# A change to a kernel

A Trainium2 kernel in raw Bass. Each change is traced through the code before it is run; then its result is given, and at the end why.

## The inputs

From the reference program:

~~~python
D_MODEL = 1024
BATCH = 1
SEQ = 256
DEPTH = 1
DEC_BATCH = 8
DEC_SEQ = 16
PAST_LEN = 256
CHUNK = 64
META = 16
HEAD_DIM = 64
MIX_WIDTH = D_MODEL
FOX_WIDTH = MIX_WIDTH // 2
FOX_HEADS = FOX_WIDTH // HEAD_DIM
DIFF_WIDTH = MIX_WIDTH - FOX_WIDTH
DIFF_HEADS = DIFF_WIDTH // (2 * HEAD_DIM)
N_IN = 3 * FOX_WIDTH + FOX_HEADS + 3 * DIFF_WIDTH
SPLITS = [int(i) for i in np.cumsum([FOX_WIDTH, FOX_WIDTH, FOX_WIDTH, FOX_HEADS, DIFF_WIDTH, DIFF_WIDTH, DIFF_WIDTH])[:-1]]
ROPE_THETA = 10000.0
Q_BLOCK = 128
N_EXPERTS = 32
TOP_K = 4
D_FF = D_MODEL
SWIGLU_LIMIT = 7.0
SWIGLU_ALPHA = 1.702
MOE_BLOCK = 128
RMS_EPS = 1e-6
FORGET_BIAS_INIT = 3.0
GAIN_NOISE = 0.01
LAMBDA_STD = 0.1
ROUTER_BIAS_STD = 0.01
BIAS_STD = 0.01
kernel_name = 'fox_diff_hybrid_stream_step'
F32 = jnp.float32
_drawn_inputs = setup_inputs
def setup_inputs(seed: int = 0) -> dict:
    key = jax.random.key(seed)
    ks = iter(jax.random.split(key, 32))
    def normal(shape, scale=1.0):
        return scale * jax.random.normal(next(ks), shape, F32)
    def gain(shape):
        return 1.0 + GAIN_NOISE * normal(shape)
    return {
        'x_prompt': normal((BATCH, SEQ, D_MODEL)),
        'x_sample': normal((DEC_BATCH, DEC_SEQ, D_MODEL)),
        'cache_fox_k': normal((DEPTH, DEC_BATCH, PAST_LEN, FOX_HEADS, HEAD_DIM)),
        'cache_fox_v': normal((DEPTH, DEC_BATCH, PAST_LEN, FOX_HEADS, HEAD_DIM)),
        'cache_fox_logf': jax.nn.log_sigmoid(FORGET_BIAS_INIT + normal((DEPTH, DEC_BATCH, PAST_LEN, FOX_HEADS))),
        'cache_diff_k': normal((DEPTH, DEC_BATCH, PAST_LEN, DIFF_HEADS, 2 * HEAD_DIM)),
        'cache_diff_v': normal((DEPTH, DEC_BATCH, PAST_LEN, DIFF_HEADS, 2 * HEAD_DIM)),
        'meta_tokens': normal((META, D_MODEL)),
        'attn_norm': gain((DEPTH, D_MODEL)),
        'w_in': normal((DEPTH, D_MODEL, N_IN), D_MODEL ** -0.5),
        'b_forget': FORGET_BIAS_INIT + normal((DEPTH, FOX_HEADS), 0.1),
        'fox_q_norm': gain((DEPTH, HEAD_DIM)),
        'fox_k_norm': gain((DEPTH, HEAD_DIM)),
        'diff_q_norm': gain((DEPTH, HEAD_DIM)),
        'diff_k_norm': gain((DEPTH, HEAD_DIM)),
        'lambda_q1': normal((DEPTH, HEAD_DIM), LAMBDA_STD),
        'lambda_k1': normal((DEPTH, HEAD_DIM), LAMBDA_STD),
        'lambda_q2': normal((DEPTH, HEAD_DIM), LAMBDA_STD),
        'lambda_k2': normal((DEPTH, HEAD_DIM), LAMBDA_STD),
        'diff_out_norm': gain((DEPTH, 2 * HEAD_DIM)),
        'w_out': normal((DEPTH, MIX_WIDTH, D_MODEL), MIX_WIDTH ** -0.5),
        'ffn_norm': gain((DEPTH, D_MODEL)),
        'w_router': normal((DEPTH, D_MODEL, N_EXPERTS), D_MODEL ** -0.5),
        'b_router': normal((DEPTH, N_EXPERTS), ROUTER_BIAS_STD),
        'w_gate_up': normal((DEPTH, N_EXPERTS, D_MODEL, 2 * D_FF), D_MODEL ** -0.5),
        'b_gate_up': normal((DEPTH, N_EXPERTS, 2 * D_FF), BIAS_STD),
        'w_down': normal((DEPTH, N_EXPERTS, D_FF, D_MODEL), D_FF ** -0.5),
        'b_down': normal((DEPTH, N_EXPERTS, D_MODEL), BIAS_STD),
    }
def setup_inputs(seed=0):
    import zlib
    import numpy as np
    out = dict(_drawn_inputs(seed))
    spreads = {}
    factors = {'fox_q_norm': 8.0,
     'fox_k_norm': 5.135,
     'diff_k_norm': 3.351,
     'b_gate_up': 8.0,
     'b_down': 8.0}
    for name, (base, spread) in spreads.items():
        noise = np.random.default_rng([zlib.crc32(name.encode()), seed]).standard_normal(out[name].shape)
        drawn = base * np.exp(spread * noise) if base else spread * noise
        out[name] = __import__('jax').numpy.asarray(drawn.astype(out[name].dtype))
    for name, factor in factors.items():
        out[name] = (out[name] * factor).astype(out[name].dtype)
    return out
~~~

## The kernel

This version passes the check below. Parts that the changes do not touch are left out, as marked.

~~~python
import concourse.bass as bass
from concourse import mybir
from contextlib import ExitStack
F32 = mybir.dt.float32
I32 = mybir.dt.int32
U32 = mybir.dt.uint32
ACT = mybir.ActivationFunctionType
ALU = mybir.AluOpType
AX = mybir.AxisListType
D = 1024
META, SEQ, BATCH_D, NEW, PAST = 16, 256, 8, 16, 256
HD = 64
FOX_H, DIFF_H = 8, 4
W = 512
E, TOPK, FF = 32, 4, 1024
P = 128
# ... lines 17 to 20 left out
TILES = [(0, META), (META, P), (META + P, P), (META + 2 * P, P)]
# ... lines 22 to 24 left out
SLOTS = 64
PAIRS = E // 2
CHUNKS_OVER = 3 * P // SLOTS - 1
# ... lines 28 to 42 left out
    before = ((i[:, None] < i[None, :]) * 1.0).astype(np.float32)
# ... lines 44 to 67 left out
def build(nc, io, out):
    ctx = ExitStack()
    with ctx:
        arena_t = ctx.enter_context(nc.sbuf_tensor("arena", [P, 53200], F32))
        arena = arena_t[:, :]
        psum = ctx.enter_context(nc.psum_tensor("psum", [P, 8 * 512], F32))
        banks = [psum[:, 512 * i:512 * (i + 1)] for i in range(8)]
        def sem(name):
            return ctx.enter_context(nc.semaphore(name))
        def at(off, n):
            return arena[:, off:off + n]
# ... lines 79 to 83 left out
        C = {}
# ... lines 85 to 97 left out
        lf_new = at3(take(64), 8, 8)
        lf = at3(take(32), 4, 8)
# ... lines 100 to 104 left out
        stat = at(take(48), 48)
# ... lines 106 to 110 left out
        a0 = cur
# ... lines 112 to 118 left out
        pT = [at3(a0 + 14560 + 384 * i, 3, 128) for i in range(2)]
        assert a0 + 15328 <= 53200
        t0 = a0 + 11392
# ... lines 122 to 130 left out
        vecs = at(a0 + 2048, 128)
# ... lines 132 to 135 left out
        dsq = at3(a0, 4, SEQ)
        dsq_s = at(a0 + 13696, 512)
        y = at3(a0, 3, D)
        x2n = at3(a0 + 3072, 3, D)
        XT = [at3(a0 + 6144 + 1024 * i, 8, P) for i in range(2)]
        w_rt = at3(a0 + 7168, 8, E)
        XTr = [XT[0], at3(a0 + 8192, 8, P), XT[0]]
        tg, tl, sg, ta = [[at(a0 + 8192 + 512 * j + 256 * i, 256) for i in range(2)] for j in range(4)]
        act = at(a0 + 10240, FF)
        actT = at3(a0 + 11264, 8, P)
        rows = at(a0 + 12288, D)
        bdn_rows = rows
        gT = at(a0 + 13312, 384)
# ... lines 149 to 155 stand in the diff
        M = at3(lf0 + 192, 3, E)
        pRK = [at3(hn0 + 2336 + 16 * i, 3, 2) for i in range(2)]
        pG = [at3(hn0 + 2336 + 16 * i + 8, 3, 2) for i in range(2)]
        pO = at(hn0 + 2368, 1)
        OVI = at(hn0 + 2370, 164).bitcast(I32)
        IDX = at(hn0 + 2536, 8).bitcast(U32)
        own_e = [at(hn0 + 2544 + 128 * i, P) for i in range(2)]
        before = at(hn0 + 2800, P)
        ovf = at(hn0 + 2928, 80)
        ovo = at(hn0 + 3008, 80)
        ovm = at(hn0 + 3088, 16)
        junk2 = act
        ident = C["ident"]
# ... lines 169 to 178 left out
        s_lfc, s_lfn, s_lfout = sem("s_lfc"), sem("s_lfn"), sem("s_lfout")
        s_store = [sem("s_store0"), sem("s_store1")]
        s_vout = sem("s_vout")
        s_xr, s_wrt, s_bdn, s_bgu = sem("s_xr"), sem("s_wrt"), sem("s_bdn"), sem("s_bgu")
        s_bef, bs_ready = sem("s_bef"), sem("bs_ready")
        gates_ready, selg_ready, h_rc = sem("gates_ready"), sem("selg_ready"), sem("h_rc")
# ... lines 185 to 189 left out
        z_done, z_sq, z_ms, z_rt, z_read, z_out, z_copied = [sem(n) for n in
# ... lines 191 to 193 left out
        lg_v, lg_a, lf_ready, lam_v, lam_a, comb_ready = [sem(n) for n in
            ("lg_v", "lg_a", "lf_ready", "lam_v", "lam_a", "comb_ready")]
        kc_T, kc_v, kc_a, kc_g = sem("kc_T"), sem("kc_v"), sem("kc_a"), sem("kc_g")
# ... lines 197 to 199 left out
        o_done, y_added, h_sq, h_ms, h_rt, h_n = [sem(n) for n in ("o_done", "y_added", "h_sq", "h_ms", "h_rt", "h_n")]
        h_T, hT_a, hT_v, logit_done, top_done, gate_done, route_done = [sem(n) for n in
            ("h_T", "hT_a", "hT_v", "logit_done", "top_done", "gate_done", "route_done")]
        rank_done, table_done, g_T, gT_copied, bd_done = [sem(n) for n in
# ... lines 204 to 212 left out
        meta0 = len(units)
        units += [(bi, *BLOCKS[bi][1:], 0) for bi in META_BLOCKS]
        units += [(5, *BLOCKS[5][1:], t) for t in (1, 2, 3)]
        NU = len(units)
        def upto(pred, n):
            return sum(1 for x in units[:n] if pred(x))
# ... lines 219 to 226 left out
        def is_n(x):
# ... lines 228 to 232 left out
        def free_zo(eng, u, o):
            before = o_before(u, o % 2)
            if before:
                i = before[-1]
                if is_n(units[i]):
                    eng.wait_ge(z_T, upto(is_n, i + 1))
                elif units[i][3] == 0:
                    eng.wait_ge(meta_v, 2 * (units[i][2] + 1))
                if stores_on(u, o % 2):
                    eng.wait_ge(s_store[o % 2], 16 * stores_on(u, o % 2))
# ... lines 243 to 246 left out
        def stores_on(u, parity):
            return sum(1 for i in o_before(u, parity) if is_st(units[i]))
# ... lines 249 to 262 left out
        s_unit = {x["s"]: i for i, x in enumerate(att) if x["where"] == "s"}
# ... lines 264 to 306 left out
        def _(sp):
            sp.dma_start(xs[0][0:META], io["meta_tokens"][:, :]).then_inc(s_x[0], 16)
# ... lines 309 to 339 left out
            def load_v3(b):
                for g, name in enumerate(("fox_v_s", "diff_v_s")):
                    sp.dma_start(v3[b % 2][META:META + NEW, g], out[name][0, b].rearrange("i h d -> i (h d)")
# ... lines 343 to 345 left out
            for u, (bi, kind, g, t) in enumerate(units):
                r0, n = TILES[t]
                name = ("fox_", "diff_")[g] + kind
                if kind != "q":
                    dst = (out[name + "_p"][0, 0, r0:r0 + n].rearrange("r h d -> r (h d)") if t < 3 else
                           out[name + "_s"][0].rearrange("b i h d -> (b i) (h d)"))
                if kind == "k":
                    sp.wait_ge(z_out, upto(is_n, u + 1))
                    sp.dma_start(dst, zo[upto(is_o, u) % 2][rows_of(u)]).then_inc(s_store[upto(is_o, u) % 2], 16)
                elif kind == "v":
                    sp.wait_ge(z_copied, u + 1 - upto(is_n, u + 1))
                    src = V[:, t - 1, g] if t in (1, 2) else zo[upto(is_o, u) % 2][rows_of(u)]
                    which = s_vout if t in (1, 2) else s_store[upto(is_o, u) % 2]
                    sp.dma_start(dst, src).then_inc(which, 16)
                if u == 0:
# ... lines 361 to 366 stand in the diff
                        for s in (2 * bi, 2 * bi + 1):
                            sp.dma_start(slot(s).rearrange("p (k n) -> p k n", k=2),
                                         io["w_out"][0, 2 * P * s:2 * P * (s + 1)].rearrange("(k p) n -> p k n", p=P)
# ... lines 370 to 373 left out
            for i in range(2):
                sp.wait_ge(s_store[i], 16 * stores_on(NU, i))
            sp.wait_ge(s_vout, 16 * 4)
# ... lines 377 to 389 stand in the diff
                    load_cache(b, "k")
                if b >= 4:
                    sp.wait_ge(mixed, turn_no[s_unit[2 * (b - 4) + 1]] + 1)
# ... lines 393 to 401 left out
            sp.dma_start(bdn_rows[0:E], io["b_down"][0]).then_inc(s_bdn, 16)
# ... lines 403 to 406 left out
            sp.dma_start(bgu_rows[0:E], io["b_gate_up"][0]).then_inc(s_bgu, 16)
# ... lines 408 to 435 left out
        def _(g_):
            steps = [0]
            def link(ins):
                steps[0] += 1
                ins.then_inc(g_step, 1)
                g_.wait_ge(g_step, steps[0])
            for g in range(2):
                nc.gpsimd.memset(at(a0 + 5248 + 1024 * g, 1024), 0.0).then_inc(zero_ready, 1)
            g_.wait_ge(s_rot, 16)
            for u, (bi, kind, g, t) in enumerate(units):
# ... lines 446 to 455 left out
                g_.wait_ge(z_scaled, upto(is_n, u + 1))
# ... lines 457 to 461 left out
                nc.gpsimd.tensor_tensor(ov[:, :, 1], ov[:, :, 1], bv[:, :, 1], ALU.add).then_inc(z_out, 1)
            g_.wait_ge(zT_copied, upto(is_n, NU))
            g_.wait_ge(s_store[1], 16 * stores_on(NU, 1))
            for s in range(2 * BATCH_D):
                b, g = s // 2, s % 2
                if s < 2:
                    nc.gpsimd.tensor_copy(kTc[g][:, :, PAST:PAST + META], kT[g][:, :, 0:META])
                else:
                    g_.wait_ge(scored, s_unit[s - 2] + 1)
                nc.gpsimd.tensor_copy(kTc[g][:, :, META + PAST:], kT[g][:, :, NKEY_P + NEW * b:NKEY_P + NEW * (b + 1)]
                                      ).then_inc(kc_g, 1)
                if g == 0:
                    if b == 0:
                        g_.wait_ge(maxed, 2 * FOX_H)
                    else:
                        g_.wait_ge(scored, s_unit[s - 2] + 1)
                    nc.gpsimd.tensor_copy(bs[0:64].rearrange("p (h i) -> p h i", h=8),
                                          ident[0:64, 8 * b:8 * b + 8].unsqueeze(2).to_broadcast([64, 8, NEW])
                                          ).then_inc(bs_ready, 1)
            def build_sel(u, pair, at_, r=None):
                n0 = [0]
                def lk(ins):
                    n0[0] += 1
                    ins.then_inc(p_step, 1)
                    g_.wait_ge(p_step, at_(n0[0]))
                    nc.gpsimd.tensor_tensor(stat[:, 42:43], stat[:, 43:44], stat[:, 43:44], ALU.add)
                lk(nc.gpsimd.tensor_copy(pRK[u], RK[:, :, bass.ds(pair * 2, 2)]))
                if r is not None:
                    lk(nc.gpsimd.tensor_copy(pO, C["offs"][:, bass.ds(r + 1, 1)]))
                    lk(nc.gpsimd.tensor_scalar(pRK[u], pRK[u], pO, None, ALU.subtract))
                for t in range(3):
                    for x in range(2):
                        cols = slice(SLOTS * x, SLOTS * (x + 1))
                        last = nc.gpsimd.tensor_scalar(sel[u][:, t, cols], C["iota"], pRK[u][:, t, x:x + 1], None, ALU.is_equal)
# ... lines 496 to 501 stand in the diff
                        cols = slice(SLOTS * x, SLOTS * (x + 1))
                        last = nc.gpsimd.tensor_scalar(selg[u][:, t, cols], C["iota"], pRK[u][:, t, x:x + 1],
                                                       pG[u][:, t, x:x + 1], ALU.is_equal, ALU.mult)
                last.then_inc(selg_ready, 1)
            g_.wait_ge(table_done, 1)
            for u in range(2):
                build_sel(u, u, lambda c, u=u: 2 * u + c)
            with g_.Fori(0, PAIRS // 2 - 1) as it:
                for u in range(2):
                    g_.wait_ge(piece_done, it * (2 * PIECES) + (u * PIECES + 17))
                    build_sel(u, it * 2 + (u + 2), lambda c, u=u: it * 4 + (4 + 2 * u + c))
            def over(p, r, at_):
                g_.wait_ge(piece_done, at_(PIECES, 0))
                build_sel(0, p, lambda c: at_(4, c - 32), r)
            g_.wait_ge(gate_done, 4)
            over_blocks(g_, over)
        @block.scalar
        def _(ac):
            steps = [0]
            def link(ins):
                steps[0] += 1
                ins.then_inc(a_step, 1)
                ac.wait_ge(a_step, steps[0])
            ac.wait_ge(gain_ready, 1)
            for t in range(4):
                n = TILES[t][1]
                ac.wait_ge(s_x[t], 16)
                link(nc.scalar.activation(junk[0:n], xs[t][0:n], ACT.Square, accum_out=stat[0:n, t:t + 1]))
            nc.scalar.activation(stat[:, 8:9], stat[:, 8:9], ACT.Square).then_inc(sq_done, 1)
            ac.wait_ge(ms_done, 1)
            nc.scalar.activation(stat[:, 4:8], stat[:, 0:4], ACT.Sqrt).then_inc(rt_done, 1)
            ac.wait_ge(vec_T, 1)
            nc.scalar.activation(gcol[:, 0:17], banks[0][:, 480:497], ACT.Copy).then_inc(gcol_done, 1)
            ac.wait_ge(gcol_done, 1)
            for t in range(4):
                r0, n = TILES[t]
# ... lines 538 to 546 left out
            nc.scalar.activation(stat[:, 10:12], stat[:, 10:12], ACT.Exp).then_inc(lam_a, 1)
            def zT_evac(u):
                bi, kind, g, t = units[u]
                r0, n = TILES[t]
# ... lines 551 to 553 left out
                if kind == "k":
                    nc.scalar.activation(kT[g][:, :, r0:r0 + n], bank[:, :, 0:n], ACT.Copy).then_inc(zT_copied, 1)
                elif t < 3:
                    nc.scalar.activation(qT[g][:, :, P * (t - 1):P * t], bank, ACT.Copy).then_inc(zT_copied, 1)
# ... lines 558 to 565 left out
            for u, (bi, kind, g, t) in enumerate(units):
# ... lines 567 to 580 left out
                else:
# ... lines 582 to 587 left out
                    nc.scalar.activation(dst, z, ACT.Copy).then_inc(z_copied, 1)
                    if t == 0:
                        for i in range(2):
                            nc.scalar.activation(v3[i][0:META, g], z, ACT.Copy).then_inc(meta_v, 1)
# ... lines 592 to 595 left out
            def kc_evac(s):
                ac.wait_ge(kc_T, 2 * s + 2)
                if s >= 2:
                    ac.wait_ge(scored, s_unit[s - 2] + 1)
                nc.scalar.activation(kTc[s % 2][:, :, P:2 * P],
                                     banks[5][:, :].rearrange("p (j r) -> p j r", j=4), ACT.Copy).then_inc(kc_a, 1)
            def exps(i):
# ... lines 603 to 608 left out
                nc.scalar.activation(probs[i % 3][:, 0:x["nk"]], banks[i % 2][:, 0:x["nk"]], ACT.Exp,
                                     bias=stat[:, 12 + i % 3:13 + i % 3],
                                     accum_out=stat[:, 16 + i % 3:17 + i % 3]).then_inc(exped, 1)
            def turn_evac(i):
# ... lines 613 to 622 left out
                nc.scalar.activation(pT[e % 2][0:nr, 2, 0:w], bank[0:nr, 2, 0:w], ACT.Copy).then_inc(turn_copied, 1)
            assert upto(is_o, NU) % 2 == 0
            ac.wait_ge(s_store[0], 16 * stores_on(NU, 0))
            for i in range(-3, NA + 2):
# ... lines 627 to 632 left out
                if i == s_unit[0] + 1:
                    ac.wait_ge(mix_copied, turn_no[s_unit[0]])
# ... lines 635 to 644 left out
            def square(t):
                ac.wait_ge(y_added, 2 * t + 2)
                link(nc.scalar.activation(junk2, y[:, t], ACT.Square, accum_out=stat[:, 20 + t:21 + t]))
                nc.scalar.activation(stat[:, 40:41], stat[:, 20:21], ACT.Copy).then_inc(h_sq, 1)
            def root(t):
                ac.wait_ge(h_ms, t + 1)
                nc.scalar.activation(stat[:, 24 + t:25 + t], stat[:, 20 + t:21 + t], ACT.Sqrt).then_inc(h_rt, 1)
            def scale(t):
                ac.wait_ge(h_rc, t + 1)
                nc.scalar.activation(x2n[:, t], y[:, t], ACT.Copy, scale=stat[:, 24 + t:25 + t]).then_inc(h_n, 1)
            def hT_evac(t):
# ... lines 656 to 658 left out
                for k in range(4):
                    last = nc.scalar.activation(XTr[t][:, k], banks[0][:, P * k:P * (k + 1)], ACT.Copy,
                                                scale=gcol[:, 8 + k:9 + k])
                last.then_inc(hT_a, 1)
            def gates(t):
                ac.wait_ge(top_done, t + 1)
                nc.scalar.activation(rt[:, 64 + 16 * t:68 + 16 * t], rt[:, 16 * t:16 * t + 4], ACT.Exp,
                                     bias=stat[:, 28 + t:29 + t], accum_out=stat[:, 32 + t:33 + t]).then_inc(gate_done, 1)
            square(0)
            root(0)
            hT_evac(0)
# ... lines 670 to 685 stand in the diff
                    last = nc.scalar.activation(XT[u][:, k], banks[6][:, P * k:P * (k + 1)], ACT.Copy,
                                                scale=gcol[:, 8 + k:9 + k])
                last.then_inc(xg_a, 1)
            def pair(at_, u, next_at=None):
# ... lines 690 to 692 left out
                if next_at:
                    gathered(next_at, 1 - u)
                ac.wait_ge(actT_done, at_(2, 1))
                nc.scalar.activation(actT[:, 0:4], banks[4].rearrange("p (c s) -> p c s", c=4), ACT.Copy).then_inc(actT_a, 1)
                ac.wait_ge(selT_done, at_(1, 1))
                nc.scalar.activation(gT, banks[3][:, 0:384], ACT.Copy).then_inc(selT_copied, 1)
# ... lines 699 to 704 stand in the diff
                pair(at_, 0)
            over_blocks(ac, over)
        @block.vector
        def _(ve):
            steps = [0]
            def link(ins):
                steps[0] += 1
                ins.then_inc(v_step, 1)
                ve.wait_ge(v_step, steps[0])
            link(nc.vector.memset(stat, 1.0))
            nc.vector.tensor_copy(stat[:, 9:10], stat[:, 8:9]).then_inc(gain_ready, 1)
            ve.wait_ge(sq_done, 1)
            nc.vector.tensor_scalar(stat[:, 0:4], stat[:, 0:4], 1.0 / D, EPS, ALU.mult, ALU.add).then_inc(ms_done, 1)
            ve.wait_ge(rt_done, 1)
            link(nc.vector.reciprocal(stat[:, 0:4], stat[:, 4:8]))
            for t in range(4):
                n = TILES[t][1]
                nc.vector.tensor_scalar(xs[t][0:n], xs[t][0:n], stat[0:n, t:t + 1], None, ALU.mult).then_inc(xn_done, 1)
            ve.wait_ge(gcol_done, 1)
            for t in range(4):
                r0, n = TILES[t]
                ve.wait_ge(xT_done, t + 1)
                for k in range(4):
                    last = nc.vector.tensor_scalar(hnT[:, 4 + k, r0:r0 + n], banks[2 * t + 1][:, P * k:P * k + n],
# ... lines 729 to 739 left out
            nc.vector.tensor_scalar(a, a, 1.0, None, ALU.add).then_inc(lg_v, 1)
# ... lines 741 to 743 left out
            nc.vector.tensor_tensor_scan(nc_p[0:8], a[:, 0:NKEY_P], a[:, 0:NKEY_P], 0.0, ALU.add, ALU.bypass
                                         ).then_inc(lf_ready, 1)
# ... lines 746 to 748 left out
            nc.vector.tensor_copy(stat[:, 9:10], stat[:, 8:9]).then_inc(lam_v, 1)
# ... lines 750 to 756 left out
            for u, (bi, kind, g, t) in enumerate(units):
# ... lines 758 to 765 left out
                nc.vector.tensor_scalar(ss8[rw, 0], ss8[rw, 0], 1.0 / HD, EPS, ALU.mult, ALU.add).then_inc(z_ms, 1)
# ... lines 767 to 784 left out
                if g == 0:
                    ins.then_inc(z_out, 1)
                    ve.wait_ge(z_out, m + 1)
                    nc.vector.tensor_copy(stat[:, 9:10], stat[:, 8:9]).then_inc(z_scaled, 1)
# ... lines 789 to 791 left out
                if m == 1:
# ... lines 793 to 796 left out
                    ins.then_inc(lf_ready, 1)
                    ve.wait_ge(lf_ready, 2)
                    nc.vector.tensor_copy(lf_new[0:META], lf[0:META, 0:1].to_broadcast([META, 8, 8])).then_inc(lf_ready, 1)
            def kc_evac(s):
                ve.wait_ge(kc_T, 2 * s + 1)
                if s >= 2:
                    ve.wait_ge(scored, s_unit[s - 2] + 1)
# ... lines 804 to 819 left out
            def norms(i):
# ... lines 821 to 825 left out
                if x.get("m") == 1:
                    link(nc.vector.tensor_tensor(r, r, stat[:, 11:12], ALU.mult))
                    nc.vector.scalar_tensor_tensor(out=pr, in0=pr, scalar=r, in1=probs[(i - 1) % 3][:, 0:x["nk"]],
                                                   op0=ALU.mult, op1=ALU.add).then_inc(normed, 1)
# ... lines 830 to 833 left out
            def mix_evac(i):
# ... lines 835 to 837 left out
                if x["where"] == "p":
                    cols = slice(P * x["qt"], P * (x["qt"] + 1))
                    if x["g"] == 0:
                        half = slice(64 * (x["h"] % 2), 64 * (x["h"] % 2) + 64)
                        ins = nc.vector.tensor_copy(oT[half, x["h"] // 2, cols], O[half, 0:P])
                    else:
                        ins = nc.vector.tensor_copy(oT[:, 4 + x["h"], cols], O[:, 0:P])
# ... lines 845 to 850 left out
            def o_evac(i):
                x, e = att[i], turn_no[i]
                ve.wait_ge(o_turned, x["s"] + 1)
                cols = slice(SEQ + NEW * x["b"], SEQ + NEW * (x["b"] + 1))
                Ov = banks[6 + e % 2][:, 256:384].rearrange("p (j i q) -> p j i q", j=4, i=2)
                if x["g"] == 0:
                    for i2 in range(2):
                        half = slice(64 * i2, 64 * i2 + 64)
                        ins = nc.vector.tensor_copy(oT[half, 0:4, cols], Ov[half, :, i2, :])
                else:
# ... lines 861 to 867 stand in the diff
                    kc_evac(att[i + 3]["s"])
                if 0 <= i + 2 < NA:
                    maxes(i + 2)
                if 0 <= i + 1 < NA:
# ... lines 872 to 876 left out
                h = i - s_unit[0] - 2
                if 0 <= h < DIFF_H:
                    ve.wait_ge(d_sum, h + 1)
                    nc.vector.tensor_scalar(dsq[:, h], banks[4][:, 0:SEQ], 1.0 / (2 * HD), EPS, ALU.mult, ALU.add
# ... lines 881 to 887 left out
            def residual(n):
                t, hf = n // 2, n % 2
                ve.wait_ge(o_done, n + 1)
                cols = slice(512 * hf, 512 * hf + 512)
                nc.vector.tensor_tensor(y[:, t, cols], banks[4 + n % 2], y[:, t, cols], ALU.add).then_inc(y_added, 1)
# ... lines 893 to 896 left out
            nc.vector.tensor_scalar(dsq_s, banks[3], 1.0 / (2 * HD), EPS, ALU.mult, ALU.add).then_inc(d_ms, 1)
# ... lines 898 to 914 left out
            def invert(t):
                ve.wait_ge(h_rt, t + 1)
                nc.vector.reciprocal(stat[:, 24 + t:25 + t], stat[:, 24 + t:25 + t]).then_inc(h_rc, 1)
                ve.wait_ge(h_rc, t + 1)
            def route(t):
# ... lines 920 to 923 left out
                link(nc.vector.scalar_tensor_tensor(out=L, in0=banks[(2, 6, 7)[t]][:, 0:32], scalar=stat[:, 24 + t:25 + t],
                                                    in1=b_rt, op0=ALU.mult, op1=ALU.add))
                link(nc.vector.max(m8, L))
                nc.vector.tensor_scalar(stat[:, 28 + t:29 + t], m8[:, 0:1], -1.0, None, ALU.mult).then_inc(top_done, 1)
                link(nc.vector.max_index(IDX, m8, L))
                link(nc.vector.tensor_copy(ix, IDX))
                link(nc.vector.tensor_scalar(M[:, t], C["iota"][:, 0:E], ix[:, 0:1], None, ALU.is_equal))
                for j in range(1, TOPK):
                    ins = nc.vector.scalar_tensor_tensor(out=M[:, t], in0=C["iota"][:, 0:E], scalar=ix[:, j:j + 1],
                                                         in1=M[:, t], op0=ALU.is_equal, op1=ALU.add)
# ... lines 934 to 936 left out
            def gate(t):
                ix = rt[:, 16 * t + 8:16 * t + 16]
                g4 = rt[:, 64 + 16 * t:68 + 16 * t]
                tmp = [rt[:, 256 + 32 * j:288 + 32 * j] for j in range(3)]
                ve.wait_ge(gate_done, t + 1)
                link(nc.vector.reciprocal(stat[:, 32 + t:33 + t], stat[:, 32 + t:33 + t]))
                link(nc.vector.tensor_scalar(g4, g4, stat[:, 32 + t:33 + t], None, ALU.mult))
                nc.vector.tensor_scalar(GT[:, t], C["iota"][:, 0:E], ix[:, 0:1], g4[:, 0:1], ALU.is_equal, ALU.mult)
                for j in range(1, TOPK):
                    ins = nc.vector.tensor_scalar(tmp[j - 1], C["iota"][:, 0:E], ix[:, j:j + 1], g4[:, j:j + 1],
                                                  ALU.is_equal, ALU.mult)
                link(ins)
                for j in range(1, TOPK):
                    link(nc.vector.tensor_tensor(GT[:, t], GT[:, t], tmp[j - 1], ALU.add))
            residual(2)
            mean(0)
            hT_evac(0)
            residual(3)
# ... lines 955 to 960 stand in the diff
            residual(5)
            hT_evac(2)
            mean(2)
# ... lines 964 to 972 stand in the diff
            link(nc.vector.scalar_tensor_tensor(out=RK[:, 1:3], in0=banks[3][:, 0:2 * E].rearrange("p (t e) -> p t e", t=2),
                                                scalar=1.0, in1=M[:, 1:3], op0=ALU.add, op1=ALU.mult))
# ... lines 975 to 988 stand in the diff
                    last = nc.vector.tensor_scalar(XT[u][:, 4 + k], banks[7][:, P * k:P * (k + 1)],
                                                   gcol[:, 12 + k:13 + k], None, ALU.mult)
                last.then_inc(xg_v, 1)
            def pair(at_, u, next_at=None):
# ... lines 993 to 1002 left out
                for n in range(4):
# ... lines 1004 to 1010 left out
                    lk(nc.vector.scalar_tensor_tensor(out=ta[n % 2], in0=tl[n % 2], scalar=1.0, in1=tg[n % 2],
                                                      op0=ALU.add, op1=ALU.mult))
# ... lines 1013 to 1016 left out
                if next_at:
                    gathered(next_at, 1 - u)
                ve.wait_ge(actT_done, at_(2, 2))
                nc.vector.tensor_copy(actT[:, 4:8], banks[5].rearrange("p (c s) -> p c s", c=4)).then_inc(actT_v, 1)
                ve.wait_ge(piece_done, at_(PIECES, PIECES))
                nc.vector.tensor_copy(rows[:, 512:1024], banks[1]).then_inc(rows_v, 1)
                for n in range(6):
                    t, hf = n // 2, n % 2
# ... lines 1025 to 1037 stand in the diff
                pair(at_, 0)
            over_blocks(ve, over)
            nc.vector.tensor_copy(stat[:, 9:10], stat[:, 8:9]).then_inc(final, 1)
        @block.tensor
        def _(pe):
            mm = nc.tensor.matmul
            pe.wait_ge(s_const, 16)
            pe.wait_ge(s_vec, 48)
            nc.tensor.transpose(banks[0][:, 480:497], vecs[0:17], ident[0:17, 0:17]).then_inc(vec_T, 1)
            pe.wait_ge(gcol_done, 1)
            for t in range(4):
                n = TILES[t][1]
                pe.wait_ge(xn_done, t + 1)
                for k in range(8):
                    last = nc.tensor.transpose(banks[2 * t + k // 4][:, P * (k % 4):P * (k % 4) + n],
                                               xs[t][0:n, P * k:P * (k + 1)], ident[0:n, 0:n])
# ... lines 1054 to 1057 left out
            for k in range(8):
                last = mm(banks[6][0:8, 0:NTOK], w_ff[:, k], hnT[:, k], start=(k == 0), stop=(k == 7))
            last.then_inc(ff_done, 1)
            def turn_z(u):
                bi, kind, g, t = units[u]
                n = TILES[t][1]
                m = upto(is_n, u)
# ... lines 1065 to 1073 left out
            for u, (bi, kind, g, t) in enumerate(units):
                r0, n = TILES[t]
                if u == meta0:
                    pe.wait_ge(s_win[5], 16)
                    for k in range(8):
                        for b, block_ in enumerate(META_BLOCKS):
                            wv = slot(2 * block_, 2).rearrange("p (k n) -> p k n", k=8)
                            last = mm(banks[7][32 * b:32 * b + META, :], hnT[:, k, 0:META], wv[:, k],
# ... lines 1082 to 1084 left out
                elif t != 0:
# ... lines 1086 to 1088 left out
                    if len(wide) >= 2:
                        i = wide[-2]
                        if is_n(units[i]):
                            pe.wait_ge(z_read, upto(is_n, i + 1))
                        else:
                            pe.wait_ge(z_copied, i + 1 - upto(is_n, i + 1))
                    wv = slot(2 * bi, 2).rearrange("p (k n) -> p k n", k=8)
                    for k in range(8):
                        last = mm(z_bank(u), hnT[:, k, r0:r0 + n], wv[:, k], start=(k == 0), stop=(k == 7))
                    last.then_inc(z_done, 1)
                if kind != "v":
                    late.append(u)
                if u == 1:
                    pe.wait_ge(lf_ready, 1)
                    for t_ in range(4):
# ... lines 1104 to 1110 stand in the diff
                turn_z(late.pop(0))
            pe.wait_ge(zT_copied, upto(is_n, NU))
            pe.wait_ge(lf_ready, 3)
            pe.wait_ge(comb_ready, 1)
            def turn_cache(s):
                b, g = s // 2, s % 2
                pe.wait_ge(s_ck[b % 2], 32 * (b // 2 + 1))
                if s >= 1:
                    pe.wait_ge(kc_v, s)
# ... lines 1120 to 1125 stand in the diff
                for t in range(2):
                    for j in range(4):
                        last = nc.tensor.transpose(banks[4 + t][:, P * j:P * (j + 1)],
                                                   cache[b % 2][:, 2 * g, t, P * j:P * (j + 1)], ident)
                    last.then_inc(kc_T, 1)
            def scores(i):
# ... lines 1132 to 1137 left out
                if x["where"] == "p":
                    q0 = P * x["qt"]
                    if g == 0:
                        h = x["h"]
                        half, j = 64 * (h % 2), h // 2
                        mm(S[:, 0:nk], ident[0:8, h:h + 1].to_broadcast([8, P]), nc_p[0:8, 0:nk],
# ... lines 1144 to 1146 left out
                    last = mm(S[:, 0:nk], qT[g][half:half + 64, j, q0:q0 + P], kT[g][half:half + 64, j, 0:nk],
# ... lines 1148 to 1160 left out
            def turn_probs(i):
# ... lines 1162 to 1167 left out
                for c, n, place in key_tiles(x):
                    cols = pr[:, c:c + n]
# ... lines 1170 to 1175 left out
            def mix(i):
# ... lines 1177 to 1182 left out
                if x["where"] == "p":
# ... lines 1184 to 1186 left out
                    if e == 2 * FOX_H:
                        pe.wait_ge(z_copied, NU - upto(is_n, NU))
                    dst = O[64 * (h % 2):64 * (h % 2) + 64, 0:P] if g == 0 else O[:, 0:P]
                    vc = slice(HD * h, HD * h + HD) if g == 0 else slice(2 * HD * h, 2 * HD * (h + 1))
                    for n_, (c, n, place) in enumerate(tiles):
                        v = V[:, place, g, vc] if place < 2 else v3[0][0:META, g, vc]
                        last = mm(dst, v, pt[0:n, place], start=(n_ == 0), stop=(n_ == len(tiles) - 1))
                else:
# ... lines 1195 to 1197 left out
                    for n_, (c, n, place) in enumerate(tiles):
                        for j in range(4):
                            vc = slice(P * j, P * (j + 1))
                            v = cache[b % 2][:, 2 * g + 1, place, vc] if place < 2 else v3[b % 2][0:n, g, vc]
                            last = mm(O[32 * j:32 * j + 32, 0:P], pt[0:n, place, 32 * j:32 * j + 32], v,
                                      start=(n_ == 0), stop=(n_ == len(tiles) - 1))
                last.then_inc(mixed, 1)
            def turn_out(i):
                x, e = att[i], turn_no[i]
# ... lines 1207 to 1212 stand in the diff
                mm(R[:, 0:NKEY_S], lf_new[0:META + NEW].rearrange("p b h -> p (b h)"), C["cumul_s"][0:META + NEW, :],
                   start=True, stop=False, skip_group_check=True)
                for t in range(2):
                    w = lf_cache[:, t].rearrange("p b h -> p (b h)")
                    mm(R[:, P * t:P * (t + 1)], w, C["cumul"][:, 0:P], start=False, stop=False, skip_group_check=True)
                    later = C["cumul"][:, P:P + 1]
                    if t == 0:
                        mm(R[:, P:PAST], w, later.to_broadcast([P, P]), start=False, stop=False, skip_group_check=True)
                    last = mm(R[:, PAST + META:NKEY_S], w, later.to_broadcast([P, NEW]), start=False, stop=(t == 1),
                              skip_group_check=True)
                last.then_inc(cum_done, 1)
            def project_out(n):
                t, hf = n // 2, n % 2
                if n >= 2:
                    pe.wait_ge(y_added, n - 1)
                for k in range(8):
                    wv = slot(k // 2).rearrange("p (k n) -> p k n", k=2)
                    last = mm(banks[4 + n % 2], oT[:, k, P * t:P * (t + 1)], wv[:, k % 2, 512 * hf:512 * hf + 512],
# ... lines 1231 to 1237 stand in the diff
                if 0 <= i + 2 < NA:
                    scores(i + 2)
                if 0 <= i < NA and att[i]["turn"]:
                    turn_probs(i)
# ... lines 1242 to 1245 left out
                h = i - s_unit[0] - 2
                if 0 <= h < DIFF_H:
                    pe.wait_ge(d_sq, h + 1)
                    pe.wait_ge(kc_v, att[i + 3]["s"] + 1)
                    mm(banks[4][:, 0:SEQ], C["ones"], dsq[:, h], start=True, stop=True).then_inc(d_sum, 1)
# ... lines 1251 to 1256 left out
            def turn_rows(t):
                pe.wait_ge(y_added, 2 * t + 2)
# ... lines 1259 to 1261 left out
                for k in range(8):
                    last = nc.tensor.transpose(banks[k // 4][:, P * (k % 4):P * (k % 4 + 1)],
                                               y[:, t, P * k:P * (k + 1)], ident)
                last.then_inc(h_T, 1)
            def logits(t):
# ... lines 1267 to 1269 left out
                for k in range(8):
                    last = mm(banks[(2, 6, 7)[t]][:, 0:32], XTr[t][:, k], w_rt[:, k], start=(k == 0), stop=(k == 7))
# ... lines 1272 to 1275 left out
            mm(banks[3], C["ones"], dsq_s, start=True, stop=True).then_inc(d_sum, 1)
# ... lines 1277 to 1289 left out
            mm(banks[2][:, 0:E], before, M[:, 0], start=True, stop=True)
            mm(R[:, 0:3 * E], C["ones"], M[:, 0:1].to_broadcast([P, 3, E]), start=True, stop=False, skip_group_check=True)
            mm(R[:, 0:E], before, M[:, 1], start=False, stop=False, skip_group_check=True)
            mm(R[:, E:3 * E], C["ones"], M[:, 1:2].to_broadcast([P, 2, E]), start=False, stop=False, skip_group_check=True)
# ... lines 1294 to 1311 stand in the diff
                for k in range(8):
                    for t in range(3):
                        last = mm(banks[6 + k // 4][:, P * (k % 4):P * (k % 4 + 1)], x2n[:, t, P * k:P * (k + 1)],
                                  sel[u][:, t], start=(t == 0), stop=(t == 2))
                    if k % 4 == 3:
                        last.then_inc(xg_done, 1)
            def pair(at_, u, arrived, next_at=None):
                pe.wait_ge(selg_ready, at_(1, 1))
                for n in range(4):
                    mm(banks[n], own_e[u][0:E], bgu_rows[0:E, 512 * n:512 * (n + 1)], start=True, stop=False,
# ... lines 1322 to 1324 left out
                for k in range(8):
                    s = [arrived(2 * k + x) for x in range(2)]
                    for n in range(4):
                        for x in range(2):
                            half = slice(SLOTS * x, SLOTS * (x + 1))
                            last = mm(banks[n][half], XT[u][:, k, half], slot(s[x])[:, 512 * n:512 * (n + 1)],
# ... lines 1331 to 1337 left out
                pe.wait_ge(y_added, at_(6, Y_BASE))
# ... lines 1339 to 1349 left out
                for i in range(4):
# ... lines 1351 to 1353 left out
                    for c in range(2):
                        for hf in range(2):
                            for x in range(2):
                                half = slice(SLOTS * x, SLOTS * (x + 1))
                                w = slot(s[x])[:, D * c + 512 * hf:D * c + 512 * (hf + 1)]
                                last = mm(banks[hf][half], actT[:, 2 * i + c, half], w, start=(i == 0 and c == 0),
                                          stop=(i == 3 and c == 1))
                                if c == 1 and hf == 1:
                                    last.then_inc(piece_done, 1)
                pe.wait_ge(selT_copied, at_(1, 1))
                for n in range(6):
                    t, hf = n // 2, n % 2
# ... lines 1366 to 1369 left out
                    else:
                        pe.wait_ge(y_added, at_(6, Y_BASE + n - 1))
                    mm(banks[4 + n % 2], gT[:, P * t:P * (t + 1)], rows[:, 512 * hf:512 * hf + 512],
                       start=True, stop=True).then_inc(scat_done, 1)
            def main(it, u, at_, nx):
                def arrived(r):
                    q = PIECES * u + r
                    s = (q + LEAD) % RING
                    pe.wait_ge(ring_in[s], it * (16 * 3) + 16 * (q // RING + 1))
                    return s
# ... lines 1380 to 1385 stand in the diff
                    s, uses, use = over_slot(r)
                    before_ = 16 * PAIRS * PIECES // RING
                    pe.wait_ge(ring_in[s], at_(16 * uses, before_ + 16 * (use + 1) - PAIRS * 16 * uses))
                    return s
                pe.wait_ge(y_added, at_(6, Y_BASE))
                gather(at_, 0)
                pair(at_, 0, arrived)
            pe.wait_ge(gate_done, 4)
# ... lines 1394 to 1398 left out
_OUTS = [("y_prompt", (1, 256, 1024)), ("y_sample", (8, 16, 1024)),
         ("fox_k_p", (1, 1, 272, 8, 64)), ("fox_v_p", (1, 1, 272, 8, 64)), ("fox_logf_p", (1, 1, 272, 8)),
         ("diff_k_p", (1, 1, 272, 4, 128)), ("diff_v_p", (1, 1, 272, 4, 128)),
         ("fox_k_s", (1, 8, 16, 8, 64)), ("fox_v_s", (1, 8, 16, 8, 64)), ("fox_logf_s", (1, 8, 16, 8)),
# ... lines 1403 to 1409 left out
    consts, rot, before = constants()
# ... lines 1411 to 1419 left out
~~~

## The check

Each version is built for the chip and then run in the instruction-level simulator with its race detector on. The run must end, and the outputs must be finite and agree with the reference within bounds. A version can fail by a data race, a semaphore race, a deadlock, NaN or inf, wrong values, a read of memory that it has not written, or a refusal by the build. The simulator fills memory that was never written with NaN and refuses most reads of bytes that still belong to an earlier tile.

## Change 1, to the kernel above

~~~diff
--- before.py
+++ after.py
@@ -149,7 +149,7 @@
         gTb = gT
         sel = [at3(a0 + 13696 + 768 * i, 3, P) for i in range(2)]
         selg = [at3(a0 + 13696 + 768 * i + 384, 3, P) for i in range(2)]
-        rt = at(a0 + 13696, 512)
+        rt = at(a0 + 11264, 512)
         bgu_rows = at(hn0, 2 * FF)
         RK = at3(lf0, 3, E)
         GT = at3(lf0 + 96, 3, E)
@@ -361,6 +361,14 @@
                     sp.wait_ge(xT_done, 4)
                     load_cache(1, "k")
                     load_cache(1, "v")
+                if u == 6:
+                    sp.wait_ge(lf_ready, 2)
+                    for t_ in range(3):
+                        r0, n = TILES[t_]
+                        sp.dma_start(out["fox_logf_p"][0, 0, r0:r0 + n], lf[0:n, t_]).then_inc(s_lfout, 16)
+                    sp.dma_start(out["fox_logf_s"][0].rearrange("b i h -> (b i) h"), lf[:, 3]).then_inc(s_lfout, 16)
+                    sp.wait_ge(s_lfout, 64)
+                    sp.dma_start(lf_new[META:META + NEW], out["fox_logf_s"][0].rearrange("b i h -> i b h")).then_inc(s_lfn, 16)
                 for bi in [b for b in range(6) if last_of(b) == u + 1]:
                     sp.wait_ge(z_done, u + 1)
                     if bi < 2:
@@ -377,13 +385,6 @@
             sp.wait_ge(meta_v, 4)
             load_v3(0)
             load_v3(1)
-            sp.wait_ge(lf_ready, 2)
-            for t in range(3):
-                r0, n = TILES[t]
-                sp.dma_start(out["fox_logf_p"][0, 0, r0:r0 + n], lf[0:n, t]).then_inc(s_lfout, 16)
-            sp.dma_start(out["fox_logf_s"][0].rearrange("b i h -> (b i) h"), lf[:, 3]).then_inc(s_lfout, 16)
-            sp.wait_ge(s_lfout, 64)
-            sp.dma_start(lf_new[META:META + NEW], out["fox_logf_s"][0].rearrange("b i h -> i b h")).then_inc(s_lfn, 16)
             for b in range(2, BATCH_D + 2):
                 if b < BATCH_D:
                     sp.wait_ge(kc_T, 4 * (b - 1))
@@ -496,6 +497,7 @@
                 last.then_inc(sel_ready, 1)
                 nc.gpsimd.tensor_copy(own_e[u][0:E].rearrange("p (x s) -> p x s", x=2),
                                       ident[0:E, bass.ds(pair * 2, 2)].unsqueeze(2).to_broadcast([E, 2, SLOTS]))
+                g_.wait_ge(gates_ready, 1)
                 lk(nc.gpsimd.tensor_copy(pG[u], GT[:, :, bass.ds(pair * 2, 2)]))
                 for t in range(3):
                     for x in range(2):
@@ -670,16 +672,15 @@
             scale(0)
             square(1)
             root(1)
+            gates(0)
             hT_evac(1)
             scale(1)
             square(2)
             hT_evac(2)
             root(2)
             scale(2)
-            for t in range(3):
-                gates(t)
-            ac.wait_ge(g_T, 1)
-            nc.scalar.activation(gTb[0:E], banks[1][0:E, 0:384], ACT.Copy).then_inc(gT_copied, 1)
+            gates(1)
+            gates(2)
             def gathered(at_, u):
                 ac.wait_ge(xg_done, at_(2, 1))
                 for k in range(4):
@@ -699,6 +700,8 @@
                 ac.wait_ge(piece_done, at_(PIECES, PIECES))
                 nc.scalar.activation(rows[:, 0:512], banks[0], ACT.Copy).then_inc(rows_a, 1)
             gathered(lambda k, c: c, 0)
+            ac.wait_ge(g_T, 1)
+            nc.scalar.activation(gTb[0:E], banks[1][0:E, 0:384], ACT.Copy).then_inc(gT_copied, 1)
             run_pairs(ac, lambda it, u, at_, nx: pair(at_, u, nx))
             def over(p, r, at_):
                 gathered(at_, 0)
@@ -861,7 +864,7 @@
                     ins = nc.vector.tensor_copy(oT[:, 4:8, cols], Ov[:, :, 0, :])
                 ins.then_inc(mix_copied, 1)
             for i in range(-3, NA + 2):
-                if i + 5 == s_unit[0]:
+                if i == -1:
                     ve.wait_ge(cum_done, 1)
                     nc.vector.tensor_copy(ncs[0:64], banks[4][0:64, 0:NKEY_S]).then_inc(ncs_ready, 1)
                 if 0 <= i + 3 < NA and att[i + 3]["where"] == "s":
@@ -955,6 +958,7 @@
             invert(0)
             mean(1)
             route(0)
+            gate(0)
             residual(4)
             hT_evac(1)
             invert(1)
@@ -964,9 +968,6 @@
             route(1)
             invert(2)
             route(2)
-            for t in range(3):
-                gate(t)
-            nc.vector.tensor_copy(stat[:, 9:10], stat[:, 8:9]).then_inc(gates_ready, 1)
             ve.wait_ge(rank_done, 1)
             nc.vector.scalar_tensor_tensor(out=RK[:, 0], in0=banks[2][:, 0:E], scalar=1.0, in1=M[:, 0],
                                            op0=ALU.add, op1=ALU.mult)
@@ -975,14 +976,18 @@
             nc.vector.tensor_scalar(RK, RK, -1.0, None, ALU.add).then_inc(table_done, 1)
             link(nc.vector.tensor_reduce(ovm[0:1], banks[3][0:1, 2 * E:3 * E].rearrange("p (a b) -> p a b", b=2),
                                          AX.X, ALU.max))
-            for r in range(CHUNKS_OVER):
-                link(nc.vector.tensor_scalar(ovf[0:1, 16 * r:16 * r + 16], ovm[0:1], float(SLOTS * (r + 1)), None,
-                                             ALU.is_gt))
-            link(nc.vector.tensor_tensor_scan(ovo[0:1, 0:80], ovf[0:1], ovf[0:1], 0.0, ALU.add, ALU.bypass))
-            link(nc.vector.tensor_copy(OVI[0:1, 160:161], ovo[0:1, 79:80]))
-            link(nc.vector.tensor_tensor(ovo[0:1, 0:80], ovo[0:1, 0:80], ovf[0:1], ALU.subtract))
-            link(nc.vector.tensor_copy(OVI[0:1, 0:80], ovf[0:1]))
-            nc.vector.tensor_copy(OVI[0:1, 80:160], ovo[0:1, 0:80]).then_inc(gate_done, 1)
+            gate(1)
+            gate(2)
+            nc.vector.tensor_copy(stat[:, 9:10], stat[:, 8:9]).then_inc(gates_ready, 1)
+            def further_blocks():
+                for r in range(CHUNKS_OVER):
+                    link(nc.vector.tensor_scalar(ovf[0:1, 16 * r:16 * r + 16], ovm[0:1], float(SLOTS * (r + 1)), None,
+                                                 ALU.is_gt))
+                link(nc.vector.tensor_tensor_scan(ovo[0:1, 0:80], ovf[0:1], ovf[0:1], 0.0, ALU.add, ALU.bypass))
+                link(nc.vector.tensor_copy(OVI[0:1, 160:161], ovo[0:1, 79:80]))
+                link(nc.vector.tensor_tensor(ovo[0:1, 0:80], ovo[0:1, 0:80], ovf[0:1], ALU.subtract))
+                link(nc.vector.tensor_copy(OVI[0:1, 0:80], ovf[0:1]))
+                nc.vector.tensor_copy(OVI[0:1, 80:160], ovo[0:1, 0:80]).then_inc(gate_done, 1)
             def gathered(at_, u):
                 ve.wait_ge(xg_done, at_(2, 2))
                 for k in range(4):
@@ -1025,13 +1030,14 @@
                     cols = slice(512 * hf, 512 * hf + 512)
                     ve.wait_ge(scat_done, at_(6, n + 1))
                     nc.vector.tensor_tensor(y[:, t, cols], banks[4 + n % 2], y[:, t, cols], ALU.add).then_inc(y_added, 1)
+            gathered(lambda k, c: c, 0)
             for t in range(3):
                 for hf in range(2):
                     n = 2 * t + hf
                     ve.wait_ge(bd_done, n + 1)
                     cols = slice(512 * hf, 512 * hf + 512)
-                    nc.vector.tensor_tensor(y[:, t, cols], banks[4 + n % 2][:, :], y[:, t, cols], ALU.add).then_inc(y_added, 1)
-            gathered(lambda k, c: c, 0)
+                    nc.vector.tensor_tensor(y[:, t, cols], banks[4 + n % 2], y[:, t, cols], ALU.add).then_inc(y_added, 1)
+            further_blocks()
             run_pairs(ve, lambda it, u, at_, nx: pair(at_, u, nx))
             def over(p, r, at_):
                 gathered(at_, 0)
@@ -1104,7 +1110,7 @@
                         a, b = TILES[t_]
                         last = nc.tensor.transpose(banks[6][0:b, 448 + 8 * t_:456 + 8 * t_], ffl[0:8, a:a + b], ident[0:8, 0:8])
                     last.then_inc(lfT_done, 1)
-                newest = u - 1 if u < meta0 else -1 if u < meta0 + 4 else meta0 if u == meta0 + 4 else u
+                newest = u - 1 if u < meta0 else -1 if u < meta0 + 4 else meta0 if u < NU - 1 else u
                 while late and late[0] <= newest:
                     turn_z(late.pop(0))
             while late:
@@ -1120,6 +1126,7 @@
                     pe.wait_ge(kc_a, s)
                 else:
                     pe.wait_ge(ncs_ready, 1)
+                    pe.wait_ge(s_store[1], 16 * stores_on(NU, 1))
                 h = s - 6
                 if 0 <= h < DIFF_H:
                     pe.wait_ge(d_ms, h + 1)
@@ -1207,6 +1214,7 @@
                 pe.wait_ge(o_copied, x["s"] + 1)
                 nc.tensor.transpose(banks[6 + e % 2][:, 256:384], o_rows, ident).then_inc(o_turned, 1)
             def cum_cached():
+                pe.wait_ge(z_copied, NU - upto(is_n, NU))
                 pe.wait_ge(s_lfc, 32)
                 pe.wait_ge(s_lfn, 16)
                 R = banks[4][0:64]
@@ -1231,7 +1239,7 @@
                               start=(k == 0), stop=(k == 7))
                 last.then_inc(o_done, 1)
             for i in range(-3, NA + 2):
-                if i + 5 == s_unit[0]:
+                if i == -1:
                     cum_cached()
                 if 0 <= i + 3 < NA and att[i + 3]["where"] == "s":
                     turn_cache(att[i + 3]["s"])
@@ -1294,18 +1302,6 @@
             pe.wait_ge(route_done, 3)
             mm(R[:, E:2 * E], before, M[:, 2], start=False, stop=False, skip_group_check=True)
             mm(R[:, 2 * E:3 * E], C["ones"], M[:, 2], start=False, stop=True, skip_group_check=True).then_inc(rank_done, 1)
-            pe.wait_ge(gates_ready, 1)
-            for t in range(3):
-                last = nc.tensor.transpose(banks[1][0:E, P * t:P * (t + 1)], GT[:, t], ident)
-            last.then_inc(g_T, 1)
-            pe.wait_ge(gT_copied, 1)
-            pe.wait_ge(s_bdn, 16)
-            for n in range(6):
-                t, hf = n // 2, n % 2
-                if n >= 2:
-                    pe.wait_ge(y_added, 6 + n - 1)
-                mm(banks[4 + n % 2], gTb[0:E, P * t:P * (t + 1)], bdn_rows[0:E, 512 * hf:512 * hf + 512],
-                   start=True, stop=True).then_inc(bd_done, 1)
             pe.wait_ge(s_bgu, 16)
             def gather(at_, u):
                 pe.wait_ge(sel_ready, at_(1, 1))
@@ -1380,6 +1376,18 @@
                 pair(at_, u, arrived, nx)
             pe.wait_ge(h_n, 3)
             gather(lambda k, c: c, 0)
+            pe.wait_ge(gates_ready, 1)
+            for t in range(3):
+                last = nc.tensor.transpose(banks[1][0:E, P * t:P * (t + 1)], GT[:, t], ident)
+            last.then_inc(g_T, 1)
+            pe.wait_ge(gT_copied, 1)
+            pe.wait_ge(s_bdn, 16)
+            for n in range(6):
+                t, hf = n // 2, n % 2
+                if n >= 2:
+                    pe.wait_ge(y_added, 6 + n - 1)
+                mm(banks[4 + n % 2], gTb[0:E, P * t:P * (t + 1)], bdn_rows[0:E, 512 * hf:512 * hf + 512],
+                   start=True, stop=True).then_inc(bd_done, 1)
             run_pairs(pe, main)
             def over(p, r_, at_):
                 def arrived(r):
~~~

### Trace

1. The diff in order.
- `rt` moves from a0+13696 to a0+11264, width 512.
- SP: the `lf` stores and the `lf_new` load move to `u == 6`, touching `lf_ready`, `s_lfout` and `s_lfn`.
- GpSimd: `gates_ready` is waited on inside `build_sel`.
- ACT: `gates(0)` goes after `root(1)`, and `gates(1)`, `gates(2)` after `scale(2)`; the `gTb` copy goes after the first `gathered`.
- VE: `ncs` is copied at `i == -1`. `gate(0)` goes after `route(0)`, and `gate(1)`, `gate(2)`, `gates_ready` go after `table_done`. `gathered` goes before the bias adds, and the overflow table after them.
- PE: `newest` changes; `turn_cache(0)` gains a wait on `s_store[1]`; `cum_cached` gains a wait on `z_copied` and runs at `i == -1`. The `GT` transposes and the bias matmuls go after the first `gather`.

2. Does the new `rt` hit live bytes? It covers 11264 to 11776. `act` (`junk2`) ends at 11264, `rows` starts at 12288, `XTr[1]` ends at 9216 and `w_rt` at 7424. Of the printed placements, only `actT` (11264 to 12288) and the early-phase area from `t0` overlap it. `actT` is written in `pair`, whose PE part first waits on `selg_ready`; that needs `gates_ready`, which VE raises after `gate(2)`, the last reader of `rt`. Closed on that side.

3. Could `oT`, still read by `project_out(4)` and `project_out(5)`, lie under the new `rt`? Its placement is left out. It has 8 x 384 = 3072 columns. `square(0)` already writes 10240 to 11264 in that phase, and the old `rt` was written from 13696 on. Between those lie 2432 columns, so `oT` does not fit. The area held attention scratch at most, and attention has ended before `route(0)`.

4. Why must `rt` move? `sel[0]` starts at 13696, and GpSimd now builds it after `table_done` while `gate(1)` and `gate(2)` still read `ix` and `g4`. With `rt` at 11264 they are disjoint. `pG` reads `GT` only after `g_.wait_ge(gates_ready, 1)`. Later trips find that semaphore still at 1, and it adds no `p_step` count, so the `at_` values stand.

5. The `gate_done` counts. ACT adds 1, 2, 3 and VE adds the fourth in `further_blocks`. `gate(0)` waits for 1, `gate(1)` for 2 and `gate(2)` for 3. VE's own increment comes after all three in its program, so it cannot stand in for one of ACT's. The waits for 4 on PE and GpSimd need all four.

6. Can ACT and VE now block each other? ACT runs `scale(0)`, `square(1)`, `root(1)`, `gates(0)`. `root(1)` needs `h_ms` 2 from `mean(1)`, and VE issues `mean(1)` before `route(0)`. `gates(0)` needs `top_done` 1 from `route(0)`, and VE then waits in `gate(0)`. `square(1)` needs `y_added` 4, from `residual(3)`, earlier still. `route(0)` already stood before `residual(4)`, so PE produces its logits without `y_added` 5. For the later tiles, `scale(2)` needs `invert(2)`, after `route(1)`. `gates(1)` and `gates(2)` then find `top_done` 2 and 3, with VE past `route(2)`. No cycle.

7. `gate` data. `GT[:, 0]` lies at lf0+96, next to the `M` that `route(0)` has just written. The three `tmp` tiles are reused by the next gate only after its predecessor's linked adds. All is VE work in SBUF with legal operands.

8. The first gather. PE waits on `h_n` 3 and `sel_ready` 1, then writes banks 6 and 7. Their previous readers `route(1)` and `route(2)` are covered by `pe.wait_ge(route_done, 3)`. The evacuations overwrite `XT[0]`, which is `XTr[2]`; `logits(2)` is ahead of the gather on PE and `xg_done` orders the copies after it. Then PE needs `gates_ready`, which VE raises before its `gathered`. ACT does `gathered` and then waits on `g_T`; PE transposes without waiting for those copies. No circle.

9. The bias part. Bank 1 is read by ACT before `gT_copied`, and PE waits for that before the matmuls and before `pair` restarts the bank. The adds raise `y_added` from 6 to 12, and PE's `6 + n - 1` waits match. They change `y` only after `bd_done`, which follows ACT's `scale(2)` through `gT_copied`, so no read of `y` is open. `ovm` reads bank 3 before `gates_ready`, so `pair`'s write to bank 3 is ordered behind it. `ovm` and `ovf` are not touched between the reduce and `further_blocks`.

10. SP at `u == 6`. `lf_ready` 2 comes from VE at `m == 1`, whose transposes PE issues at `u == 1`. Weights for those units precede this point. The DRAM row is read back after `s_lfout` 64, as the Trainium skill's DMA page asks (completion semaphore, not queue order). The `lf_new` halves written by VE (rows 0 to 15) and DMA (16 to 31) are disjoint.

11. What did the old place imply? `s_lfn` came after SP's waits on all stores, so `cum_done`, which PE raises behind its wait on `s_lfn`, protected VE's cache copies over `zo[1]`. The new wait on `s_store[1]` in `turn_cache(0)` goes through `kc_T` to VE; ACT and GpSimd have their own store waits. `cum_cached` writes bank 4, and the `z_copied` wait covers the late v units, while `zT_copied` covers the turned units. VE reads bank 4 before `ncs_ready`, which PE awaits before `turn_cache(0)`. The place of `ncs` is left out.

12. The order at `i == -1`: PE issues `scores(0)` at -2, then `cum_cached`, then `scores(1)`. VE does `maxes(0)` at -2, then waits on `cum_done`. PE does not need `maxes(1)` for the cumulation. Closed.

13. `newest`. With five blocks of three, four meta units and three more, `meta0` is 15 and NU is 22. At u = 19 `meta0` is turned; at u = 20 now only `meta0` again, and the other meta k waits until u = 21, after its matmul. That matmul takes the bank of u = 19 and waits for its `z_copied`. ACT must first copy the meta v units. If meta order is k, v, k, v, the second k needs only the first k's turn, the last v shares `zo` parity with the first v, and unit 21 shares it with the second k or a v; all release. If the order were k, k, v, v, the last v would need the second k's turn, after matmul 21, and that would hang. `META_BLOCKS` is left out. The reference's column order q, k, v, q, k, v suggests the harmless one, and `meta_v` counting by `g` fits both.

14. Weighing. No printed line gives a fault. The riskiest new access is `sel` built while the gates still run, closed by `rt` at a0+11264 and the `gates_ready` wait in front of `pG`. The remaining doubts are the unseen order of `META_BLOCKS` and the place of `ncs`. The forecast is a pass.

Verdict before the run: it passes the check (chance of passing: 77 in 100).

### Result

The version passed the check.

## Why change 1 passed

A near version failed with a data race:

~~~text
RaceCondition: Single-core race (core 0)
WRITE(arena) without proper synchronization with prior op READ(arena) that updates s_store1 to 96, but this WRITE only waited on s_store1 >= 80. The prior op is SDMA packets on HWDGE queue of SP (qSPDynamicHW) engines 0,1,2,3,4,5,6,7,8,9,10,11,12,13,14,15 (#66 on engine 0).
Prior Instruction I-142 :  SP DMACopy wait:S[z_copied]>=8 out=[dt.float32@out_diff_v_s_set:[[512, 128], [1, 512]]] in=[dt.float32@arena_set+50706:[[53200, 128], [1, 512]]] queue=qSPDynamicHW mode=Copy oob_is_err=True cce_op=AluOpType.bypass single_packet=False ant_dge_precooked=True  update:S[s_store1]+=16
[cut]
~~~

From that version to this one:

~~~diff
--- before.py
+++ after.py
@@ -150,5 +150,5 @@
         sel = [at3(a0 + 13696 + 768 * i, 3, P) for i in range(2)]
         selg = [at3(a0 + 13696 + 768 * i + 384, 3, P) for i in range(2)]
-        rt = at(a0 + 13696, 512)
+        rt = at(a0 + 11264, 512)
         bgu_rows = at(hn0, 2 * FF)
         RK = at3(lf0, 3, E)
@@ -975,10 +975,10 @@
                                                 scalar=1.0, in1=M[:, 1:3], op0=ALU.add, op1=ALU.mult))
             nc.vector.tensor_scalar(RK, RK, -1.0, None, ALU.add).then_inc(table_done, 1)
+            link(nc.vector.tensor_reduce(ovm[0:1], banks[3][0:1, 2 * E:3 * E].rearrange("p (a b) -> p a b", b=2),
+                                         AX.X, ALU.max))
             gate(1)
             gate(2)
             nc.vector.tensor_copy(stat[:, 9:10], stat[:, 8:9]).then_inc(gates_ready, 1)
             def further_blocks():
-                link(nc.vector.tensor_reduce(ovm[0:1], banks[3][0:1, 2 * E:3 * E].rearrange("p (a b) -> p a b", b=2),
-                                             AX.X, ALU.max))
                 for r in range(CHUNKS_OVER):
                     link(nc.vector.tensor_scalar(ovf[0:1, 16 * r:16 * r + 16], ovm[0:1], float(SLOTS * (r + 1)), None,
@@ -1127,4 +1127,5 @@
                 else:
                     pe.wait_ge(ncs_ready, 1)
+                    pe.wait_ge(s_store[1], 16 * stores_on(NU, 1))
                 h = s - 6
                 if 0 <= h < DIFF_H:
~~~

The weakest place is the move of the `lf` stores to `u == 6`. In the old place SP first ran `sp.wait_ge(s_store[i], 16 * stores_on(NU, i))`. Then `s_lfn`, `cum_done`, `ncs_ready` and `kc_T` carried that order to the engines that copy the turned cache. The move cuts that chain. In the version that passes, `turn_cache(0)` holds `pe.wait_ge(s_store[1], 16 * stores_on(NU, 1))`, so `kc_T` again implies that every store from `zo[1]` has finished.

The near version lacks that line. Its message names I-142, the SP copy into `out_diff_v_s`, which reads arena offset 50706 and raises `s_store1` to 96. The later write had waited only for 80, one store of 16 short of six. The writer is cut off. It is likely a `kc_evac` copy: GpSimd waits for the full `s_store[1]` count itself, while ACT's printed wait covers `s_store[0]` only. The placement of `kTc` and `zo` is left out.

The rule comes from the code and the message: a compute engine may rewrite bytes that a DMA reads only once that DMA is known complete, here by its full semaphore count. The Trainium skill's DMA page says only the full increment shows a DMA complete.

The near version also had `rt` under `sel[0]`, and read bank 3 for `ovm` only after `gates_ready`. Its run stopped before showing either (not run).

On a chip. No chip run of this version is shown, and a pass in the simulator leaves that open.

The trace in hindsight. The forecast was right. Step 11 decided it: it found that the moved load used to carry SP's store waits, and that the new `s_store[1]` wait replaces them through `kc_T`. Steps 4 and 9 rightly close the overlap of `rt` with `sel[0]` and the early read of bank 3. One sentence of step 11 is false for `zo[1]`: it says that ACT has its own store wait, but the printed one, `ac.wait_ge(s_store[0], 16 * stores_on(NU, 0))`, covers `s_store[0]` only, so for `zo[1]` ACT's cache copies also lean on `kc_T`. Step 13 rested on the unseen `META_BLOCKS`, on the unseen `is_o` and on a guess at the order; steps 3 and 11 rested on unseen places of `oT` and `ncs`. The simulator pass settles that the meta order does not hang and that it found no race at `ncs`. Step 14 ranked the `sel` access as riskiest, while the near run failed at the place of step 11.

To carry over. When a DMA is moved earlier in its queue, list the waits that stood before it and follow its semaphore onward: each engine that relied on them for reuse of a buffer still being stored needs to know those stores complete by another path, here the full store count.
